# A change to a kernel

A Trainium2 kernel in raw Bass. Each change is traced through the code before it is run; then its result is given, and at the end why.

## The inputs

From the reference program:

~~~python
D_MODEL = 1024
BATCH = 1
SEQ = 256
DEPTH = 1
CHUNK = 64
MIX_WIDTH = D_MODEL
ATT_WIDTH = D_MODEL // 2
HD = 64
N_Q = ATT_WIDTH // HD
N_KV = 2
GROUP = N_Q // N_KV
ML_WIDTH = MIX_WIDTH - ATT_WIDTH
ML_H = 4
ML_D = ML_WIDTH // ML_H
CONV_W = 4
ROPE_THETA = 10000.0
ATT_Q_W = N_Q * HD
ATT_KV_W = N_KV * HD
IN_SIZES = (ATT_Q_W, ATT_KV_W, ATT_KV_W, ML_WIDTH, ML_WIDTH, ML_WIDTH, ML_WIDTH, ML_H, ML_H)
IN_WIDTH = ATT_Q_W + 2 * ATT_KV_W + 4 * ML_WIDTH + 2 * ML_H
N_MEM = 256
MEM_HEADS = 4
MEM_HD = D_MODEL // MEM_HEADS
N_EXPERTS = 32
TOP_K = 4
D_FF = D_MODEL
SWIGLU_LIMIT = 7.0
SWIGLU_ALPHA = 1.702
MOE_BLOCK = 256
DEEPNORM_ALPHA = (2.0 * DEPTH) ** 0.25
DEEPNORM_BETA = (8.0 * DEPTH) ** -0.25
LN_EPS = 1e-5
kernel_name = 'hybrid_swa_mlstm_moe_encoder_layer'
_drawn_inputs = setup_inputs
def setup_inputs(seed: int = 0) -> dict:
    key = jax.random.key(seed)
    ks = iter(jax.random.split(key, 32))
    nrm = lambda shape: jax.random.normal(next(ks), shape, jnp.float32)
    L = DEPTH
    beta = DEEPNORM_BETA
    col_scale = np.concatenate([
        np.ones(ATT_Q_W + ATT_KV_W), np.full(ATT_KV_W, beta),
        np.ones(2 * ML_WIDTH), np.full(ML_WIDTH, beta), np.ones(ML_WIDTH + 2 * ML_H)]).astype(np.float32)
    return {
        'x': nrm((BATCH, SEQ, D_MODEL)),
        'mem': nrm((BATCH, N_MEM, D_MODEL)),
        'w_in': nrm((L, D_MODEL, IN_WIDTH)) * (D_MODEL ** -0.5) * jnp.asarray(col_scale),
        'conv_w': nrm((L, CONV_W, 2 * ML_WIDTH)) * (CONV_W ** -0.5),
        'conv_b': 0.02 * nrm((L, 2 * ML_WIDTH)),
        'attn_sinks': 0.5 * nrm((L, N_Q)),
        'b_igate': 0.1 * nrm((L, ML_H)),
        'b_fgate': jnp.linspace(3.0, 6.0, ML_H)[None, :] + 0.1 * nrm((L, ML_H)),
        'mlstm_norm_w': 1.0 + 0.02 * nrm((L, ML_WIDTH)),
        'w_out': nrm((L, MIX_WIDTH, D_MODEL)) * (MIX_WIDTH ** -0.5) * beta,
        'ln1_g': 1.0 + 0.02 * nrm((L, D_MODEL)),
        'ln1_b': 0.02 * nrm((L, D_MODEL)),
        'w_cq': nrm((L, D_MODEL, D_MODEL)) * (D_MODEL ** -0.5),
        'w_ck': nrm((L, D_MODEL, D_MODEL)) * (D_MODEL ** -0.5),
        'w_cv': nrm((L, D_MODEL, D_MODEL)) * (D_MODEL ** -0.5) * beta,
        'w_co': nrm((L, D_MODEL, D_MODEL)) * (D_MODEL ** -0.5) * beta,
        'ln2_g': 1.0 + 0.02 * nrm((L, D_MODEL)),
        'ln2_b': 0.02 * nrm((L, D_MODEL)),
        'w_router': nrm((L, D_MODEL, N_EXPERTS)) * (D_MODEL ** -0.5),
        'b_router': 0.01 * nrm((L, N_EXPERTS)),
        'w_gu': nrm((L, N_EXPERTS, D_MODEL, 2 * D_FF)) * (D_MODEL ** -0.5) * beta,
        'b_gu': 0.02 * nrm((L, N_EXPERTS, 2 * D_FF)),
        'w_down': nrm((L, N_EXPERTS, D_FF, D_MODEL)) * (D_FF ** -0.5) * beta,
        'b_down': 0.02 * nrm((L, N_EXPERTS, D_MODEL)),
        'ln3_g': 1.0 + 0.02 * nrm((L, D_MODEL)),
        'ln3_b': 0.02 * nrm((L, D_MODEL)),
    }
def setup_inputs(seed=0):
    import zlib
    import numpy as np
    out = dict(_drawn_inputs(seed))
    spreads = {}
    factors = {'conv_b': 8.0,
     'attn_sinks': 56.068,
     'b_igate': 64.0,
     'mlstm_norm_w': 23.522,
     'b_router': 7.414,
     'b_gu': 8.0,
     'b_down': 6.277,
     'ln3_g': 8.03,
     'ln3_b': 7.986}
    for name, (base, spread) in spreads.items():
        noise = np.random.default_rng([zlib.crc32(name.encode()), seed]).standard_normal(out[name].shape)
        drawn = base * np.exp(spread * noise) if base else spread * noise
        out[name] = __import__('jax').numpy.asarray(drawn.astype(out[name].dtype))
    for name, factor in factors.items():
        out[name] = (out[name] * factor).astype(out[name].dtype)
    return out
~~~

## The kernel

This version passes the check below. Parts that the changes do not touch are left out, as marked.

~~~python
from contextlib import ExitStack
import concourse.bass as bass
from concourse import mybir
F32 = mybir.dt.float32
BF16 = mybir.dt.bfloat16
I32 = mybir.dt.int32
U32 = mybir.dt.uint32
ALU = mybir.AluOpType
ACT = mybir.ActivationFunctionType
AX_X = mybir.AxisListType.X
P = 128
D = 1024
SEQ = 256
TT = SEQ // P
KT = D // P
CHUNK = 64
NCHUNK = SEQ // CHUNK
HD = 64
# ... lines 19 to 27 left out
N_EXP = 32
TOP_K = 4
# ... lines 30 to 32 left out
DEEPNORM_ALPHA = 2.0 ** 0.25
# ... lines 34 to 41 left out
SLOTS = 32
GROUPS = P // SLOTS
Q = D // GROUPS
MAX_PASSES = N_EXP + (SEQ * TOP_K) // (SLOTS + 1) + 2
# ... lines 46 to 48 left out
SLOT = 4096
# ... lines 50 to 57 left out
UNIT_SLOT = [6, 4, 0, 8, 10, 2]
# ... lines 59 to 65 stand in the diff
def front_slot(piece):
    n = PIECES.index(piece)
    return n % FRONT_SLOTS, n // FRONT_SLOTS + (n % FRONT_SLOTS > 0)
def layer_program(nc, x, memT, x_kv, w_mq, w_in, conv_p, early, early_par, late, w_out, ln_p, ln2_cols, w_cq, w_ck, w_cv, w_co,
                  w_router, b_router, w_gu, b_gu, w_down, b_down, out):
    with ExitStack() as ctx:
        def sb(name, shape, dt=F32):
            return ctx.enter_context(nc.sbuf_tensor(name, shape, dt))
        def sem(name):
            return ctx.enter_context(nc.semaphore(name))
        ring = sb("ring", [P, RING * SLOT])
        res = sb("res", [P, TT, D])
# ... lines 78 to 86 stand in the diff
            return ring[:, i * SLOT:(i + 1) * SLOT]
# ... lines 88 to 97 left out
        tT = S11[:, 0:half].rearrange("p (k t) -> p k t", k=KT)
        lnp = S11[:, half:SLOT]
# ... lines 100 to 127 left out
        sinks, bgate, normw = (early_c[:, E_PAR:E_PAR + 8], early_c[:, E_PAR + 8:E_PAR + 16],
# ... lines 129 to 134 stand in the diff
        bdown3 = route_c[:, 0:4 * P].bitcast(BF16)
        iota = late_c[:, L_IOTA:L_IOTA + SLOTS]
        key_row = late_c[:, L_KEYROW:L_KEYROW + N_EXP]
        rank_at = late_c[:, L_RANK:L_RANK + N_EXP]
# ... lines 139 to 179 left out
        xg = wk[:, 0:256].rearrange("p (b g s) -> p b g s", b=2, g=GROUPS)
        xg_second = sm[:, 0:256].rearrange("p (b g s) -> p b g s", b=2, g=GROUPS)
# ... lines 182 to 189 left out
        sgm = wk[:, 1664:1664 + Q]
        actT = wk[:, 1920:1920 + 2 * P].rearrange("p (b g s) -> p b g s", b=2, g=GROUPS)
        bdown_parts = wk[:, 1152:1152 + D // 2].bitcast(BF16)
# ... lines 193 to 199 stand in the diff
        onehot = wk[:, 2176:2432].rearrange("p (j e) -> p j e", j=8)
# ... lines 201 to 203 left out
        own_count, keys, beaten, placed, pos_row, earlier, npass_row, npass_own = (wk[:, 512 + 32 * i:544 + 32 * i] for i in range(8))
# ... lines 205 to 213 left out
        first, last = wk[:, 2960:2961], wk[:, 2961:2962]
# ... lines 215 to 218 left out
        logits = wk[:, 3296:3360].rearrange("p (t e) -> p t e", t=TT)
        top8 = wk[:, 3104:3120].rearrange("p (t k) -> p t k", t=TT)
        idx8 = wk[:, 3120:3136].bitcast(U32).rearrange("p (t k) -> p t k", t=TT)
        eg = wk[:, 3144:3152].rearrange("p (t k) -> p t k", t=TT)
        rmax = wk[:, 3152:3154]
# ... lines 224 to 227 left out
        selm = wk[:, 3232:3296].rearrange("p (t e) -> p t e", t=TT)
# ... lines 229 to 244 left out
        asum = sm[:, 188:204].rearrange("p (t h) -> p t h", t=TT)
        asnk = sm[:, 204:220].rearrange("p (t h) -> p t h", t=TT)
        lst = sm[:, 220:244].rearrange("p (t c s) -> p t c s", t=TT, c=2)
        lag = sm[:, 244:248].rearrange("p (t s) -> p t s", t=TT)
# ... lines 249 to 259 stand in the diff
        sums_ready, third_ready, values_ready = sem("sums_ready"), sem("third_ready"), sem("values_ready")
# ... lines 261 to 267 left out
        router_landed, bdown_landed = sem("router_landed"), sem("bdown_landed")
        ln_landed = [sem(f"ln{i}_landed") for i in range(1, 4)]
# ... lines 270 to 281 left out
        var_ready, lnlog_ready, normed = sem("var_ready"), sem("lnlog_ready"), sem("normed")
# ... lines 283 to 285 left out
        rmax_ready, rexp_ready, sel_ready, rank_ready = sem("rmax_ready"), sem("rexp_ready"), sem("sel_ready"), sem("rank_ready")
        tables_ready = sem("tables_ready")
# ... lines 288 to 297 stand in the diff
        gcl_ready, sgm_ready, act_ready = sem("gcl_ready"), sem("sgm_ready"), sem("act_ready")
        scT_done, scT_ready, aT_done, aT_ready = sem("scT_done"), sem("scT_ready"), sem("aT_done"), sem("aT_ready")
        y_ready, scattered = sem("y_ready"), sem("scattered")
        xrows_ready, xgT_done = sem("xrows_ready"), sem("xgT_done")
# ... lines 302 to 305 left out
        weighted, spread_ready, scale_ready, shifted = sem("weighted"), sem("spread_ready"), sem("scale_ready"), sem("shifted")
        def columns(w, c0, n):
# ... lines 308 to 318 left out
        UNITS = ["akav", "mq", "mk", "aq", "ck0", "ck1", "cvA", "hmT", "pv",
# ... lines 320 to 323 left out
        taken = {u: pair_taken[i % 2] for i, u in enumerate(UNITS)}
        TAKEN_BEFORE = {u: sum(TAKES[w] for w in UNITS[i % 2:i:2]) for i, u in enumerate(UNITS)}
        def unit_banks(u):
            p_ = PAIR_COUNT[u][0]
            return psum[2 * p_], psum[2 * p_ + 1]
        def wait_unit(eng, u):
            eng.wait_ge(pair_ready[PAIR_COUNT[u][0]], PAIR_COUNT[u][1])
        def wait_piece_used(eng, piece):
# ... lines 332 to 343 left out
            else:
# ... lines 345 to 350 stand in the diff
            for i in range(HEAD):
                kk = slice(HEAD_K * i, HEAD_K * i + HEAD_K)
                sp.dma_start(head[:, kk, :], x_kv[:, kk, :]).then_inc(head_landed[i], 16)
            def load_piece(n, piece):
# ... lines 355 to 358 left out
                sp.dma_start(slot_view(s, width), columns(w, c0, width)).then_inc(slot_landed[s], 16)
# ... lines 360 to 373 left out
            def load_unit(e, u, i):
# ... lines 375 to 380 stand in the diff
                e, c = FILL_ORDER[n]
                s = chunk_slot(e, c)
                if n < RING:
# ... lines 384 to 391 left out
                    elif s == 10:
# ... lines 393 to 400 stand in the diff
                src = w_gu[bass.ds(e, 1), i].rearrange("o p n -> (o p) n") if i < 2 else w_down[bass.ds(e, 1)].rearrange("o p n -> (o p) n")
# ... lines 402 to 447 left out
            sp.dma_start(ln3p, ln_p[2:3].to_broadcast([P, 2 * D])).then_inc(ln_landed[2], 16)
            sp.wait_ge(last_ready, 1)
            sp.dma_start(out[P:2 * P, 0:512], res[:, 1, 0:512]).then_inc(stored, 16)
# ... lines 451 to 453 left out
            sp.dma_start(out[P:2 * P, 512:D], res[:, 1, 512:D]).then_inc(stored, 16)
            sp.wait_ge(final_ready, 2)
            sp.dma_start(out[0:P, 512:D], normal_rows[:, 512:D]).then_inc(stored, 16)
            sp.wait_ge(stored, 32 * TT)
        @block.gpsimd
        def _(pool):
            steps_done = [0]
            def link(ins):
                steps_done[0] += 1
                ins.then_inc(pool_step, 1)
                pool.wait_ge(pool_step, steps_done[0])
            nc.gpsimd.memset(ones, 1.0).then_inc(zero_done, 1)
# ... lines 466 to 471 stand in the diff
            pool.wait_ge(parts_ready, 1)
# ... lines 473 to 488 left out
            nc.gpsimd.memset(lnm, 0.0).then_inc(bdown_split, 1)
# ... lines 490 to 513 left out
            link(tt(values[1][0], values[1][1], stage4, add))
# ... lines 515 to 524 stand in the diff
        def _(pe):
            mm = nc.tensor.matmul
            def open_unit(u):
                i = UNITS.index(u)
                if i > 1:
                    wait_taken(pe, UNITS[i - 2])
                return unit_banks(u)
            def close_unit(u, ins):
                ins.then_inc(pair_ready[PAIR_COUNT[u][0]], 1)
# ... lines 534 to 562 left out
            for k in range(KT):
# ... lines 564 to 566 left out
                for t in range(TT):
                    ins = mm(b1[:, VG * t:VG * t + VG], xk[:, k, t * P:(t + 1) * P], w[:, k, P:KV_W], start=k == 0 and t == 0, stop=k == KT - 1,
                             skip_group_check=True)
# ... lines 570 to 747 left out
            pe.wait_ge(router_scaled, 1)
# ... lines 749 to 776 left out
            def transpose_half(t, i, bank):
                for k in range(4 * i, 4 * i + 4):
                    ins = nc.tensor.transpose(bank[:, (k % 4) * P:(k % 4) * P + P], res[:, t, k * P:(k + 1) * P], ident)
# ... lines 780 to 791 stand in the diff
# ... lines 792 to 804 left out
            close_unit("x2T0", transpose_half(0, 1, b[1]))
            pe.wait_ge(co_sums, 4)
            last_product(Y, by_k(attended[1][1]), co_t4)
# ... lines 808 to 827 stand in the diff
            mm(psum[4][:, 32:64], strict, selm[:, 1, :], start=False, stop=True).then_inc(rank_ready, 1)
            for t in range(TT):
                ins = mm(psum[7][:, 32:64], ones, selm[:, t, :], start=t == 0, stop=t == 1)
# ... lines 831 to 833 left out
            def strip(bank, g):
# ... lines 835 to 843 stand in the diff
                ins.then_inc(gath_done, 1)
            def transpose_gathered():
                for b in range(2):
                    ins = nc.tensor.transpose(psum[5][:, b * P:(b + 1) * P], xrows.rearrange("p (q b) -> p b q", b=2)[:, b, :], ident)
                ins.then_inc(xgT_done, 1)
            def scatter(end=False):
                for t in range(TT):
                    for d in range(2):
                        r = slice(64 * d, 64 * d + 64)
                        ins = mm(psum[2 * t + d][:], scatT[r, t * P:(t + 1) * P], ysb[r, :], start=False, stop=end,
                                 skip_group_check=True)
# ... lines 855 to 858 left out
            wait_taken(pe, "logit")
# ... lines 860 to 867 left out
            def gate_and_up(bank, rows, words, c):
                w = words.rearrange("p (j n) -> p j n", j=2)
                for kk in range(2):
                    for g in range(GROUPS):
                        ins = mm(hidden(bank, g), rows[:, kk, c, :], half_columns(w[:, kk, :], g), start=False, stop=2 * c + kk == KT - 1,
                                 skip_group_check=True)
# ... lines 874 to 1033 left out
            with pe.Fori(heavy_turn + 1, LOOPS - 1) as it:
                for u in range(UNROLL):
# ... lines 1036 to 1041 stand in the diff
                all_passes(LOOPS - 1, u, ending=u == UNROLL - 1)
            total = pe.snap(passes, min_val=1, max_val=MAX_PASSES)
            pe.wait_ge(y_ready, total + 1)
            pe.wait_ge(scT_ready, total + 1)
            scatter(end=True)
            shifts = ln3p[:, D:2 * D]
# ... lines 1048 to 1055 stand in the diff
        @block.scalar
        def _(act_e):
            steps_done = [0]
            af = nc.scalar.activation
            def link(ins):
                steps_done[0] += 1
                ins.then_inc(act_step, 1)
                act_e.wait_ge(act_step, steps_done[0])
            act_e.dma_start(convp[:], conv_p).then_inc(conv_landed, 16)
            act_e.wait_ge(head_landed[HEAD - 1], 16)
            act_e.dma_start(early_c[:, E_PAR:E_W], early_par.rearrange("(o n) -> o n", o=1).to_broadcast([P, E_W - E_PAR])).then_inc(par_landed, 16)
# ... lines 1067 to 1077 left out
            af(av[CHUNK:P, 2, :], vals[0:CHUNK, 1, :], ACT.Copy).then_inc(taken["akav"], 1)
            wait_taken(act_e, "akav")
            SWAP = [(32 * i, 32 * (i ^ 1)) for i in range(4)]
            for d, o in SWAP:
                af(akrot[d:d + 32, :], akT[o:o + 32, CHUNK:], ACT.Copy).then_inc(krot_ready, 1)
            act_e.wait_ge(slot_landed[front_slot("mq")[0]], 16)
            act_e.dma_start(late_c[:], late[:, 0:L_W]).then_inc(late_landed, 16)
            act_e.dma_start(strict, late[:, L_STRICT:L_STRICT + P]).then_inc(late_landed, 16)
            for i in range(3):
# ... lines 1087 to 1093 stand in the diff
            af(sigq[:, 4:8], mkT, ACT.Sigmoid).then_inc(sig_ready, 1)
            nc.scalar.preload_act_table_set(EXP_LN)
            def take_T(u, dst, which=(0, 1)):
                wait_unit(act_e, u)
                for i in which:
                    af(dst[:, 2 * i:2 * i + 2, :], unit_banks(u)[i][:].rearrange("p (m t) -> p m t", m=2), ACT.Copy).then_inc(taken[u], 1)
            take_T("aq", aqT)
            act_e.wait_ge(mask_ready, TT)
            for b, s in enumerate((0, 0, 1)):
                for h in range(ML_H):
                    row = psum[6][:, h * P:(h + 1) * P] if b == 1 else masked[:, s, h, :]
                    af(decay[:, b, h, :], row, ACT.Exp, bias=csrc[:, s, h:h + 1], scale=-1.0).then_inc(decay_ready, 1)
            act_e.wait_ge(fm_ready, 1)
            af(dmin, fm, ACT.Exp, scale=-1.0).then_inc(dmin_ready, 1)
            act_e.wait_ge(decay_ready, 12)
            wait_taken(act_e, "aq")
            for d, o in SWAP:
                af(qrot[d:d + 32], aqT[o:o + 32], ACT.Copy).then_inc(qrot_ready, 1)
# ... lines 1112 to 1115 left out
            def copy_values(t, bank):
                af(mv1[:, t, :, 0:P], bank[:].rearrange("p (h d) -> p h d", h=ML_H), ACT.Copy).then_inc(mo_copied, 1)
            act_e.wait_ge(mo_product, 1)
            af(sigo[:, 0, :], psum[2][:], ACT.Copy).then_inc(mo_copied, 1)
            for t in range(TT):
                act_e.wait_ge(sco_ready, t + 1)
                for i in range(2):
                    af(prob[:, t, 4 * i:4 * i + 4, :], psum[4 + 2 * t + i][:].rearrange("p (h k) -> p h k", h=4), ACT.Copy,
                       scale=float(HD) ** -0.5).then_inc(sco_read, 1)
# ... lines 1125 to 1154 left out
            def rstd(first, t):
                act_e.wait_ge(var_ready, first + t + 1)
                link(af(lnt[:, 8 + t:9 + t], lag[:, t, 1:2], ACT.Ln, bias=epsc))
                af(lrs[:, t:t + 1], lnt[:, 8 + t:9 + t], ACT.Exp, scale=-0.5).then_inc(lnlog_ready, 1)
            def take_transposed(u, t, halves):
                wait_unit(act_e, u)
                for i in halves:
                    af(tT[:, 4 * i:4 * i + 4, t * P:(t + 1) * P], unit_banks(u)[i][:].rearrange("p (k t) -> p k t", k=4), ACT.Copy).then_inc(taken[u], 1)
            act_e.wait_ge(wo_product, 4)
            act_e.dma_start(lnp, ln_p[0:1].to_broadcast([P, 2 * D])).then_inc(ln_landed[0], 16)
# ... lines 1165 to 1172 left out
            def copy_query(t, i, bank):
                af(queries[t][i], bank[:].rearrange("p (m t) -> p m t", m=4), ACT.Copy).then_inc(cq_copied, 1)
# ... lines 1175 to 1189 left out
            for h in range(MEM_H):
                act_e.wait_ge(cpT_ready, h + 1)
                af(cPT[:, :, h, :], psum[4 + h][:].rearrange("p (m t) -> p m t", m=2), ACT.Copy).then_inc(cpT_read, 1)
# ... lines 1193 to 1216 stand in the diff
            act_e.wait_ge(tables_ready, 1)
# ... lines 1218 to 1220 left out
            def sigmoid(j):
                act_e.wait_ge(gcl_ready, j + 1)
                af(sgm, gcl, ACT.Sigmoid, scale=SWIGLU_ALPHA).then_inc(sgm_ready, 1)
# ... lines 1224 to 1250 stand in the diff
                one_pass(j)
# ... lines 1252 to 1266 left out
            af(rstd_last, ident, ACT.Copy, scale=lrs[:, 0:1]).then_inc(spread_ready, 1)
            for i in range(2):
                act_e.wait_ge(shifted, i + 1)
                af(normal_rows[:, 512 * i:512 * i + 512], psum[6 + i][:], ACT.Copy).then_inc(final_ready, 1)
        @block.vector
        def _(dve):
            steps_done = [0]
            v = nc.vector
            def link(ins):
                steps_done[0] += 1
                ins.then_inc(dve_step, 1)
                dve.wait_ge(dve_step, steps_done[0])
            def bc(ap, shape):
                return ap.to_broadcast(shape)
# ... lines 1281 to 1379 left out
            for b in range(3):
# ... lines 1381 to 1390 stand in the diff
                    link(v.memset(prob[0:CHUNK, 0, :, 0:CHUNK], -BIG))
# ... lines 1392 to 1394 left out
                v.tensor_tensor(prob[:, t], prob[:, t], bc(amax[:, t].rearrange("p (h o) -> p h o", o=1), [P, N_Q, P]), ALU.subtract).then_inc(pmax_ready, 1)
# ... lines 1396 to 1402 left out
            for t in range(TT):
# ... lines 1404 to 1407 left out
                v.tensor_tensor(prob[:, t], prob[:, t], bc(asum[:, t].rearrange("p (h o) -> p h o", o=1), [P, N_Q, P]), ALU.mult).then_inc(prob_ready, 1)
            def add_values(t, bank):
                vals = mv1[:, t, :, 0:P]
                v.tensor_tensor(vals, vals, bank[:].rearrange("p (h d) -> p h d", h=ML_H), ALU.add).then_inc(mo_added, 1)
# ... lines 1412 to 1624 left out
            dve.wait_ge(co_added, 6)
# ... lines 1626 to 1633 stand in the diff
            dve.wait_ge(co_added, 8)
            link(half_statistics(1, 1))
            v.bn_aggr(lag[:, 1, :], lst[:, 1].rearrange("p c s -> p (c s)")).then_inc(var_ready, 1)
            dve.wait_ge(var_ready, TT + 2)
            dve.wait_ge(low_ready, 1)
# ... lines 1639 to 1650 stand in the diff
                ins = v.max(top8[:, t, :], logits[:, t, :])
            link(ins)
            link(v.memset(top8[:, :, TOP_K:8], 3.0e38))
            for t in range(TT):
# ... lines 1655 to 1671 stand in the diff
            count_row = psum[7][:, 32:64]
            link(v.tensor_tensor(steps, bc(count_row[:, 0:1], [P, SEQ // SLOTS]), thresholds, ALU.is_gt))
# ... lines 1674 to 1678 left out
            link(v.tensor_scalar(beaten, keys, key_own, None, ALU.is_gt))
# ... lines 1680 to 1690 stand in the diff
            halves = thresholds.rearrange("p (o i two) -> p o i two", o=1, two=2)
            v.tensor_tensor(steps_of[:, :, :, 0], bc(count_row.rearrange("p (e o) -> p e o", o=1), [P, N_EXP, SEQ // SLOTS // 2]),
                            bc(halves[:, :, :, 0], [P, N_EXP, SEQ // SLOTS // 2]), ALU.is_gt)
            link(v.tensor_tensor(steps_of[:, :, :, 1], bc(rounding.rearrange("p (e o) -> p e o", o=1), [P, N_EXP, SEQ // SLOTS // 2]),
# ... lines 1695 to 1715 left out
            v.tensor_scalar(nwt[:, 12:13], rel[:, 0:1], 0.0, None, ALU.mult).then_inc(y_ready, 1)
# ... lines 1717 to 1745 left out
            def passes_till(place, least):
# ... lines 1747 to 1753 stand in the diff
                    ins.then_inc(dve_step, 1)
                    dve.wait_ge(dve_step, j * STEPS + (loop_base + count[0]))
# ... lines 1756 to 1761 stand in the diff
                dve.wait_ge(sgm_ready, j + 1)
                chain(v.tensor_tensor(sgm, sgm, gcl, ALU.mult))
                v.scalar_tensor_tensor(out=act, in0=ucl, scalar=1.0, in1=sgm, op0=ALU.add, op1=ALU.mult).then_inc(act_ready, 1)
                dve.wait_ge(aT_done, j + 1)
                v.tensor_copy(actT, psum[4][:, 0:2 * P].rearrange("p (b g s) -> p b g s", b=2, g=GROUPS)).then_inc(aT_ready, 1)
                dve.wait_ge(scT_done, j + 1)
                dve.wait_ge(hot_ready, j + 2)
                mark_gates(chain)
# ... lines 1770 to 1788 stand in the diff
            tail = [0]
            def link(ins):
                tail[0] += 1
                ins.then_inc(tail_step, 1)
                dve.wait_ge(tail_step, tail[0])
            for t in range(TT):
# ... lines 1795 to 1798 left out
                v.bn_aggr(lag[:, t, :], lst[:, t].rearrange("p c s -> p (c s)")).then_inc(var_ready, 1)
            dve.wait_ge(ln_landed[2], 16)
# ... lines 1801 to 1807 left out
            newton(lrs, lag[:, :, 1], 2, nwt[:, 8:10]).then_inc(scale_ready, 1)
# ... lines 1809 to 1816 left out
def tables():
# ... lines 1818 to 1829 left out
    late = np.zeros((P, L_STRICT + P), f)
# ... lines 1831 to 1838 left out
    late[:, L_RANK:L_RANK + N_EXP] = np.array(RANK_AT, f)[None, :]
    late[:, L_THR:L_THR + SEQ // SLOTS] = np.arange(SEQ // SLOTS)[None, :] * SLOTS
    late[:, L_THR] = -1.0
    late[:, L_KEY] = np.tile(keys, GROUPS)
# ... lines 1843 to 1848 stand in the diff
    import numpy as np
    import concourse.bacc as bacc
    from concourse.bass_utils import run_bass_kernel_spmd
    early, late = tables()
# ... lines 1853 to 1860 left out
    arrays = {
        "x": lay(x[0]), "memT": lay(mem[0].T), "x_kv": x_kv, "w_mq": w_mq, "w_in": lay(w_in),
        "conv_p": lay(conv.reshape(CONV_W + 1, 8, P).transpose(2, 1, 0)),
        "early": early,
# ... lines 1865 to 1871 stand in the diff
    }
    arrays = {f"in_{k}": np.asarray(a) for k, a in arrays.items()}
# ... lines 1874 to 1879 left out
~~~

## The check

Each version is built for the chip and then run in the instruction-level simulator with its race detector on. The run must end, and the outputs must be finite and agree with the reference within bounds. A version can fail by a data race, a semaphore race, a deadlock, NaN or inf, wrong values, a read of memory that it has not written, or a refusal by the build. The simulator fills memory that was never written with NaN and refuses most reads of bytes that still belong to an earlier tile. The race detector takes semaphore waits and drains, with what follows from them, as order. Queue order serves between TensorE's matmuls and transposes, except in the row-tile case below; on another engine it does not order a compute instruction's write after an earlier compute instruction's read, whatever the distance. It also counts as data races, when nothing orders them, two engines on one PSUM bank and 32-partition quadrant, reads included; two matmuls from different row tiles of one tiling mode into one bank and quadrant; and two Pool instructions in which different Q7 cores both read or both write the same 16 partitions, the cores being counted from each operand's start partition. A wait on an engine's compute instruction covers its earlier compute instructions. Most reads of SBUF or PSUM bytes last written under another tensor's name are refused, padding included.

## Change 1, to the kernel above

~~~diff
--- before.py
+++ after.py
@@ -59,7 +59,7 @@
 FILL_ORDER = [(0, 2), (0, 0), (0, 1), (0, 4), (0, 5), (0, 3), (1, 1), (1, 2), (1, 0), (1, 4), (1, 5), (1, 3)]
 E_TRI, E_COS, E_SIN, E_NEG, E_POS, E_PAR = 0, 128, 384, 640, 768, 896
 E_W = E_PAR + 8 + 8 + ML_W
-L_ID, L_IOTA, L_KEYROW, L_RANK, L_THR, L_KEY, L_E, L_SEL, L_AID, L_W = 0, 128, 192, 224, 256, 264, 265, 266, 268, 396
+L_ID, L_IOTA, L_KEYROW, L_RANK, L_THR, L_KEY, L_E, L_SEL, L_AID, L_STACK, L_ALPHA, L_W = 0, 128, 192, 224, 256, 264, 265, 266, 268, 396, 428, 432
 L_STRICT = L_W
 ROWS = 3 * 8
 L_EVEN = L_STRICT + P
@@ -78,9 +78,10 @@
         late_c = sb("late_c", [P, L_W])
         route_c = sb("route_c", [P, 4 * P])
         brow = sb("brow", [P, N_EXP])
+        shift_rows = sb("shift_rows", [P, Q])
         convp = sb("convp", [P, 8, CONV_W + 1])
         bgu3 = sb("bgu3", [P, 2 * D_FF], BF16)
-        sm = sb("sm", [P, 400])
+        sm = sb("sm", [P, 318])
         wk = sb("wk", [P, 3424])
         psum = [ctx.enter_context(nc.psum_tensor(f"bank{i}", [P, 512], F32)) for i in range(8)]
         def slot_words(i):
@@ -129,6 +130,8 @@
                                early_c[:, E_PAR + 16:E_PAR + 16 + ML_W])
         ident = late_c[:, L_ID:L_ID + P]
         scaled_ident = late_c[:, L_AID:L_AID + P]
+        stack_ident = late_c[:, L_STACK:L_STACK + N_EXP]
+        alpha_of = late_c[:, L_ALPHA:L_ALPHA + GROUPS]
         first_sel = late_c[:, L_SEL:L_SEL + 1]
         ones, strict = route_c[:, 0:P], route_c[:, P:2 * P]
         router_w = route_c[:, 2 * P:4 * P].rearrange("p (k e) -> p k e", k=KT)
@@ -193,7 +196,7 @@
         bdown_raw, bdown_rest = S9[:, D:2 * D], S8[:, 0:D]
         bias_w = wk[:, 0:256].rearrange("p (k e) -> p k e", k=KT)
         router_sums, router_rows = wk[:, 256:320], wk[:, 320:384]
-        rstd_diag = wk[:, 1664:1664 + P]
+        router_strips = wk[:, 0:2 * P]
         others = wk[:, 448:512].rearrange("p (t e) -> p t e", t=TT)
         shift = wk[:, 384:448].rearrange("p (t e) -> p t e", t=TT)
         ysb = wk[:, 2176:2688]
@@ -249,11 +252,12 @@
         lrs = sm[:, 248:250]
         cmax = sm[:, 250:258]
         csum = sm[:, 258:266]
-        lnt = sm[:, 266:282]
-        nwt = sm[:, 282:298]
-        epsc = sm[:, 298:299]
-        ln2g, ln2b = sm[:, 300:300 + KT], sm[:, 308:308 + KT]
-        lnm = sm[:, 316:318]
+        lnt = sm[:, 266:276]
+        nwt = sm[:, 276:292]
+        epsc = sm[:, 292:293]
+        ln2g, ln2b = sm[:, 294:294 + KT], sm[:, 302:302 + KT]
+        shift_cols = sm[:, 310:318].rearrange("p (b g) -> p b g", b=2)
+        lnm = sm[:, 286:288]
         unit_landed = [sem(f"unit_landed{i}") for i in range(UNROLL * UNITS_PER_EXPERT)]
         slot_landed = {i: sem(f"slot_landed{i}") for i in (*range(FRONT_SLOTS), *range(FRONT_SLOTS, RING, 2))}
         cq_product, cq_sums, cq_copied, cq_added = sem("cq_product"), sem("cq_sums"), sem("cq_copied"), sem("cq_added")
@@ -288,10 +292,11 @@
         order_ready = sem("order_ready")
         co_product, co_sums, co_added = sem("co_product"), sem("co_sums"), sem("co_added")
         low_ready, low_taken = sem("low_ready"), sem("low_taken")
-        rstd_ready, x2_ready, router_scaled = sem("rstd_ready"), sem("x2_ready"), sem("router_scaled")
+        rstd_ready, router_scaled = sem("rstd_ready"), sem("router_scaled")
         osel_ready, bias_used = sem("osel_ready"), sem("bias_used")
         centred, scaled_rows, lnm_ready = sem("centred"), sem("scaled_rows"), sem("lnm_ready")
-        high_ready, high_taken = sem("high_ready"), sem("high_taken")
+        strips_done, strips_taken = sem("strips_done"), sem("strips_taken")
+        shift_zeroed, shift_landed = sem("shift_zeroed"), sem("shift_landed")
         bdown_split, bdown_moved = sem("bdown_split"), sem("bdown_moved")
         chunk_used = [sem(f"chunk_used{c}") for c in range(EXP_CHUNKS)]
         hot_ready, hotg_ready, gath_done, xg_ready = sem("hot_ready"), sem("hotg_ready"), sem("gath_done"), sem("xg_ready")
@@ -345,6 +350,7 @@
                 wait_unit(eng, piece)
         def wait_taken(eng, u):
             eng.wait_ge(taken[u], TAKEN_BEFORE[u] + TAKES[u])
+        logit_sums = psum[7][:, 2 * N_EXP:4 * N_EXP]
         block = ctx.enter_context(nc.Block())
         @block.sync
         def _(sp):
@@ -375,6 +381,9 @@
                 at = UNIT_SLOT[u * UNITS_PER_EXPERT + i] * SLOT
                 src = w_gu[bass.ds(e, 1), i].rearrange("o p n -> (o p) n") if i < 2 else w_down[bass.ds(e, 1)].rearrange("o p n -> (o p) n")
                 sp.dma_start(ring[:, at:at + 2 * SLOT], src).then_inc(unit_landed[u * UNITS_PER_EXPERT + i], 16)
+            sp.wait_ge(shift_zeroed, 1)
+            for i in range(GROUPS):
+                sp.dma_start(shift_rows[32 * i:32 * i + 1, :], ln_p[1:2, D + Q * i:D + Q * i + Q]).then_inc(shift_landed, 16)
             for n in range(UNROLL * EXP_CHUNKS):
                 if n == LATE_AT:
                     load_piece(PIECES.index(LATE_PIECE), LATE_PIECE)
@@ -393,8 +402,7 @@
                         sp.wait_ge(cpT_ready, MEM_H)
                     else:
                         wait_unit(sp, "logit")
-                        sp.wait_ge(x2_ready, 1)
-                        sp.wait_ge(high_ready, 1)
+                        sp.wait_ge(centred, 3)
                 load_piece_of_expert(e, c)
             def load_last_pieces(e, i, used):
                 at = UNIT_SLOT[UNITS_PER_EXPERT + i]
@@ -466,6 +474,7 @@
             nc.gpsimd.memset(av[0:CHUNK, 0, :], 0.0)
             nc.gpsimd.memset(akT[:, 0:CHUNK], 0.0)
             nc.gpsimd.memset(epsc, LN_EPS)
+            nc.gpsimd.memset(shift_rows[:], 0.0).then_inc(shift_zeroed, 1)
             nc.gpsimd.memset(mv1[:, :, :, P:P + 1], 1.0)
             nc.gpsimd.memset(bgu_raw, 0.0).then_inc(zero_done, 1)
             pool.wait_ge(bgu_landed, 48)
@@ -515,10 +524,6 @@
             link(tt(values[1][1], values[1][1], stage5, add))
             wait_taken(pool, "cvB2")
             tt(values[0][1], values[0][1], stage3, add).then_inc(values_ready, 1)
-            low_cols = res[:, 1, 0:512]
-            pool.wait_ge(ln_landed[1], 16)
-            pool.wait_ge(scaled_rows, 1)
-            nc.gpsimd.tensor_tensor(low_cols, low_cols, lnp[:, D:D + 512], ALU.add).then_inc(x2_ready, 1)
             pool.wait_ge(tables_ready, 1)
             nc.gpsimd.tensor_copy(bdown3, bdown_parts).then_inc(bdown_moved, 1)
         @block.tensor
@@ -780,12 +785,19 @@
                 return ins
             def router(t, i, bank):
                 for k in range(4 * i, 4 * i + 4):
-                    ins = mm(bank[:, t * N_EXP:(t + 1) * N_EXP], tT[:, k, t * P:(t + 1) * P], router_w[:, k, :], start=k == 0, stop=k == KT - 1)
+                    f = slice(N_EXP * (k % 4), N_EXP * (k % 4) + N_EXP)
+                    ins = mm(bank[f, 0:P], router_w[:, k, :], tT[:, k, t * P:(t + 1) * P], start=i == 0, stop=i == 1, skip_group_check=True)
                 return ins
+            def sum_strips(t):
+                pe.wait_ge(strips_taken, t + 1)
+                return mm(logit_sums[:, t * N_EXP:(t + 1) * N_EXP], router_strips[:, t * P:(t + 1) * P], stack_ident, start=True, stop=True)
             def open_sum(t, d):
                 mm(psum[2 * t + d][:], no_rows[:, 0:P], no_rows, start=True, stop=False, skip_group_check=True)
             def add_rows(t, d):
                 mm(psum[2 * t + d][:], scaled_ident, res[:, t, d * 512:(d + 1) * 512], start=False, stop=False, skip_group_check=True)
+                for i in range(2):
+                    mm(psum[2 * t + d][:, Q * i:Q * i + Q], alpha_of[:, 2 * d + i:2 * d + i + 1].to_broadcast([P, P]), shift_rows[:], start=False, stop=False,
+                       skip_group_check=True)
             last_product(X, by_k(attended[0][0]), co_quarter[0][0])
             wait_taken(pe, "oT1")
             last_product(Y, by_k(attended[0][1]), co_quarter[1][0])
@@ -808,20 +820,17 @@
             pe.wait_ge(co_added, 6)
             b = open_unit("x2T1")
             transpose_half(1, 0, b[0]).then_inc(low_ready, 1)
-            lg = open_unit("logit")[0]
-            router(0, 0, lg)
-            router(0, 1, lg)
+            lg = open_unit("logit")
+            router(0, 0, lg[0])
+            router(0, 1, lg[0]).then_inc(strips_done, 1)
             pe.wait_ge(co_added, 8)
             close_unit("x2T1", transpose_half(1, 1, b[1]))
             pe.wait_ge(low_taken, 1)
-            router(1, 0, lg)
+            router(1, 0, lg[1])
+            sum_strips(0)
             wait_taken(pe, "x2T1")
-            close_unit("logit", router(1, 1, lg))
-            mm(psum[5][:], ident, lnp[:, D + 512:2 * D], start=True, stop=False)
-            pe.wait_ge(spread_ready, 1)
-            pe.wait_ge(centred, 2)
-            mm(psum[5][:], rstd_diag, res[:, 1, 512:D], start=False, stop=True).then_inc(high_ready, 1)
-            pe.wait_ge(normed, TT + 1)
+            router(1, 1, lg[1]).then_inc(strips_done, 1)
+            close_unit("logit", sum_strips(1))
             pe.wait_ge(sel_ready, 1)
             mm(psum[4][:, 0:32], strict, selm[:, 0, :], start=True, stop=True)
             mm(psum[4][:, 32:64], ones, selm[:, 0, :], start=True, stop=False)
@@ -835,9 +844,8 @@
                 return psum[bank][SLOTS * g:SLOTS * g + SLOTS, :]
             def gather(first=False):
                 for t in range(TT):
-                    if first and t == 1:
-                        pe.wait_ge(x2_ready, 1)
-                        pe.wait_ge(high_taken, 1)
+                    if first:
+                        pe.wait_ge(scaled_rows, 2 * t + 1)
                     for g in range(GROUPS):
                         ins = mm(strip(6, g)[:, 0:Q], hot[:, t, :], res[:, t, Q * g:Q * g + Q],
                                  start=t == 0, stop=t == 1, skip_group_check=True)
@@ -1036,6 +1044,7 @@
                     all_passes(it, u)
             for u in range(UNROLL):
                 if u == UNROLL - 1:
+                    pe.wait_ge(shift_landed, 16 * GROUPS)
                     for t in range(TT):
                         for d in range(2):
                             add_rows(t, d)
@@ -1048,8 +1057,9 @@
             pe.wait_ge(ln_landed[2], 16)
             for i in range(2):
                 mm(psum[6 + i][:], ident, shifts[:, 512 * i:512 * i + 512], start=True, stop=False)
+            pe.wait_ge(xg_ready, total + 1)
             keep_warm(5)
-            pe.wait_ge(spread_ready, 2)
+            pe.wait_ge(spread_ready, 1)
             for i in range(2):
                 pe.wait_ge(weighted, i + 1)
                 mm(psum[6 + i][:], rstd_last, res[:, 0, 512 * i:512 * i + 512], start=False, stop=True).then_inc(shifted, 1)
@@ -1087,7 +1097,7 @@
                 act_e.dma_start(bgu_raw[N_EXP * i:N_EXP * (i + 1), :], b_gu).then_inc(bgu_landed, 16)
             act_e.dma_start(router_w, w_router.rearrange("(k p) n -> p k n", p=P)).then_inc(router_landed, 16)
             act_e.dma_start(brow[:], b_router.rearrange("(o n) -> o n", o=1).to_broadcast([P, N_EXP])).then_inc(router_landed, 16)
-            act_e.dma_start(sm[:, 300:300 + 2 * KT], ln2_cols).then_inc(router_landed, 16)
+            act_e.dma_start(sm[:, 294:294 + 3 * KT], ln2_cols).then_inc(router_landed, 16)
             wait_taken(act_e, "mq")
             af(sigq[:, 0:4], mqT, ACT.Sigmoid).then_inc(sig_ready, 1)
             wait_taken(act_e, "mk")
@@ -1193,24 +1203,26 @@
             take_T("oT0", tT[:, 0:4])
             take_T("oT1", tT[:, 4:8])
             act_e.wait_ge(co_product, 4)
-            act_e.dma_start(lnp, ln_p[1:2].to_broadcast([P, 2 * D])).then_inc(ln_landed[1], 16)
+            act_e.dma_start(lnp[:, 0:D], ln_p[1:2, 0:D].to_broadcast([P, D])).then_inc(ln_landed[1], 16)
             rstd(TT, 0)
             take_transposed("x2T0", 0, (0, 1))
             act_e.wait_ge(low_ready, 1)
             af(tT[:, 0:4, P:2 * P], unit_banks("x2T1")[0][:].rearrange("p (k t) -> p k t", k=4), ACT.Copy).then_inc(low_taken, 1)
-            rstd(TT, 1)
+            act_e.wait_ge(strips_done, 1)
+            af(router_strips[:, 0:P], unit_banks("logit")[0][:, 0:P], ACT.Copy).then_inc(strips_taken, 1)
             wait_unit(act_e, "x2T1")
             af(tT[:, 4:8, P:2 * P], unit_banks("x2T1")[1][:].rearrange("p (k t) -> p k t", k=4), ACT.Copy).then_inc(taken["x2T1"], 1)
-            act_e.wait_ge(centred, 1)
+            rstd(TT, 1)
+            act_e.wait_ge(strips_done, 2)
+            af(router_strips[:, P:2 * P], unit_banks("logit")[1][:, 0:P], ACT.Copy).then_inc(strips_taken, 1)
+            act_e.wait_ge(centred, 2)
             act_e.wait_ge(rstd_ready, 2)
+            af(res[:, 0, :], res[:, 0, :], ACT.Copy, scale=lrs[:, 0:1]).then_inc(scaled_rows, 1)
             af(res[:, 1, 0:512], res[:, 1, 0:512], ACT.Copy, scale=lrs[:, 1:2]).then_inc(scaled_rows, 1)
-            af(rstd_diag, ident, ACT.Copy, scale=lrs[:, 1:2]).then_inc(spread_ready, 1)
-            act_e.wait_ge(high_ready, 1)
-            af(res[:, 1, 512:D], psum[5][:], ACT.Copy).then_inc(high_taken, 1)
+            act_e.wait_ge(centred, 3)
+            af(res[:, 1, 512:D], res[:, 1, 512:D], ACT.Copy, scale=lrs[:, 1:2]).then_inc(scaled_rows, 1)
             act_e.wait_ge(gath_done, 1)
             af(xrows, psum[6][:, 0:Q], ACT.Copy).then_inc(xrows_ready, 1)
-            act_e.wait_ge(xgT_done, 1)
-            af(wk[:, 0:2 * P], psum[5][:, 0:2 * P], ACT.Copy).then_inc(xg_ready, 1)
             act_e.wait_ge(rmax_ready, 1)
             for t in range(TT):
                 af(eg[:, t, :], top8[:, t, 0:TOP_K], ACT.Exp, bias=rmax[:, t:t + 1], accum_out=rsum[:, t:t + 1]).then_inc(rexp_ready, 1)
@@ -1224,27 +1236,25 @@
             def gates(j):
                 act_e.wait_ge(scT_done, j + 1)
                 af(scatT, psum[7][:, 0:SEQ], ACT.Copy).then_inc(scT_ready, 1)
-            def gathered(j, columns):
+            def gathered(j):
                 act_e.wait_ge(gath_done, j + 1)
                 af(xrows, psum[6][:, 0:Q], ACT.Copy).then_inc(xrows_ready, 1)
-                act_e.wait_ge(xgT_done, j + 1)
-                af(columns, psum[5][:, 0:2 * P], ACT.Copy).then_inc(xg_ready, 1)
             def rows_out(j):
                 act_e.wait_ge(chunk_used[5], j + 1)
                 af(ysb, psum[7][:], ACT.Copy).then_inc(y_ready, 1)
             def one_pass(j):
                 sigmoid(j)
                 gates(j)
-                gathered(j + 1, wk[:, 0:2 * P])
+                gathered(j + 1)
                 rows_out(j)
             def two_passes(j):
-                gathered(j + 1, sm[:, 0:2 * P])
+                gathered(j + 1)
                 gates(j)
                 sigmoid(j)
                 sigmoid(j + 1)
                 rows_out(j)
                 gates(j + 1)
-                gathered(j + 2, wk[:, 0:2 * P])
+                gathered(j + 2)
                 rows_out(j + 1)
             till_first = passes_till(0, 1)
             with act_e.Fori(0, till_first) as j:
@@ -1381,10 +1391,9 @@
                 v.scalar_tensor_tensor(out=decay[:, b], in0=psum[5 + b][:].rearrange("p (h t) -> p h t", h=ML_H), scalar=float(P) ** -0.5,
                                        in1=decay[:, b], op0=ALU.mult, op1=ALU.mult).then_inc(wts_ready, 1)
             def newton(y, var, n, tmp):
-                link(v.tensor_tensor(tmp, y, y, ALU.mult))
-                link(v.scalar_tensor_tensor(out=tmp, in0=var, scalar=epsc, in1=tmp, op0=ALU.add, op1=ALU.mult))
-                link(v.tensor_scalar(tmp, tmp, -0.5, 1.5, ALU.mult, ALU.add))
-                return v.tensor_tensor(y, y, tmp, ALU.mult)
+                link(v.scalar_tensor_tensor(out=tmp, in0=var, scalar=epsc, in1=y, op0=ALU.add, op1=ALU.mult))
+                link(v.scalar_tensor_tensor(out=tmp, in0=tmp, scalar=-0.5, in1=y, op0=ALU.mult, op1=ALU.mult))
+                return v.scalar_tensor_tensor(out=y, in0=tmp, scalar=1.5, in1=y, op0=ALU.add, op1=ALU.mult)
             def window_softmax(t):
                 dve.wait_ge(sco_read, 2 * t + 2)
                 if t == 0:
@@ -1626,8 +1635,8 @@
             half_statistics(1, 0)
             wait_unit(dve, "x2T0")
             dve.wait_ge(ln_landed[1], 16)
-            link(v.scalar_tensor_tensor(out=res[:, 0, :], in0=res[:, 0, :], scalar=lag[:, 0, 0:1], in1=lnp[:, 0:D], op0=ALU.subtract, op1=ALU.mult))
-            v.scalar_tensor_tensor(out=res[:, 0, :], in0=res[:, 0, :], scalar=lrs[:, 0:1], in1=lnp[:, D:2 * D], op0=ALU.mult, op1=ALU.add).then_inc(normed, 1)
+            v.scalar_tensor_tensor(out=res[:, 0, :], in0=res[:, 0, :], scalar=lag[:, 0, 0:1], in1=lnp[:, 0:D], op0=ALU.subtract,
+                                   op1=ALU.mult).then_inc(centred, 1)
             dve.wait_ge(co_product, 7)
             dve.wait_ge(co_added, 7)
             add_product(1, 1, Y).then_inc(co_added, 1)
@@ -1639,12 +1648,13 @@
             v.scalar_tensor_tensor(out=res[:, 1, 0:512], in0=res[:, 1, 0:512], scalar=lag[:, 1, 0:1], in1=lnp[:, 0:512], op0=ALU.subtract,
                                    op1=ALU.mult).then_inc(centred, 1)
             fold(1)
-            wait_unit(dve, "x2T1")
-            v.scalar_tensor_tensor(out=res[:, 1, 512:D], in0=res[:, 1, 512:D], scalar=lag[:, 1, 0:1], in1=lnp[:, 512:D], op0=ALU.subtract,
-                                   op1=ALU.mult).then_inc(centred, 1)
+            def add_shift(j, columns):
+                dve.wait_ge(xgT_done, j + 1)
+                v.tensor_tensor(columns, psum[5][:, 0:2 * P].rearrange("p (b g s) -> p b g s", b=2, g=GROUPS),
+                                bc(shift_cols.rearrange("p b (g o) -> p b g o", o=1), [P, 2, GROUPS, SLOTS]), ALU.add).then_inc(xg_ready, 1)
             wait_unit(dve, "logit")
             for t in range(TT):
-                v.scalar_tensor_tensor(out=logits[:, t, :], in0=unit_banks("logit")[0][:, t * N_EXP:(t + 1) * N_EXP], scalar=lrs[:, t:t + 1], in1=shift[:, t, :],
+                v.scalar_tensor_tensor(out=logits[:, t, :], in0=logit_sums[:, t * N_EXP:(t + 1) * N_EXP], scalar=lrs[:, t:t + 1], in1=shift[:, t, :],
                                        op0=ALU.mult, op1=ALU.add).then_inc(taken["logit"], 1)
             wait_taken(dve, "logit")
             for t in range(TT):
@@ -1655,17 +1665,13 @@
                 ins = v.match_replace(others[:, t, :], top8[:, t, :], logits[:, t, :], -3.0e38)
             link(ins)
             v.tensor_tensor(selm, others, logits, ALU.not_equal).then_inc(sel_ready, 1)
-            for t in range(TT):
-                ins = v.max_index(idx8[:, t, :], top8[:, t, :], logits[:, t, :])
-            link(ins)
-            v.tensor_scalar(rmax, top8[:, :, 0], -1.0, None, ALU.mult).then_inc(rmax_ready, 1)
+            wait_unit(dve, "x2T1")
+            v.scalar_tensor_tensor(out=res[:, 1, 512:D], in0=res[:, 1, 512:D], scalar=lag[:, 1, 0:1], in1=lnp[:, 512:D], op0=ALU.subtract,
+                                   op1=ALU.mult).then_inc(centred, 1)
             dve.wait_ge(rank_ready, 1)
             rank = psum[4][:, 0:64].rearrange("p (t e) -> p t e", t=TT)
             link(v.tensor_tensor(hot, bc(rank[:, :, 0:1], [P, TT, SLOTS]), bc(iota.rearrange("p (o s) -> p o s", o=1), [P, TT, SLOTS]), ALU.is_equal))
             v.tensor_tensor(hot, hot, bc(selm[:, :, 0:1], [P, TT, SLOTS]), ALU.mult).then_inc(hot_ready, 1)
-            v.tensor_tensor(onehot.rearrange("p (t k) e -> p t k e", t=TT),
-                            bc(iota[:, 0:N_EXP].rearrange("p (o q e) -> p o q e", o=1, q=1), [P, TT, TOP_K, N_EXP]),
-                            bc(idx8[:, :, 0:TOP_K].rearrange("p t (k o) -> p t k o", o=1), [P, TT, TOP_K, N_EXP]), ALU.is_equal)
             link(v.tensor_copy(dest, rank))
             v.memset(nwt[:, 14:15], 0.0).then_inc(aT_ready, 1)
             dve.wait_ge(rank_ready, 2)
@@ -1680,11 +1686,19 @@
             link(v.reduce_sum(rank_own, beaten, AX_X))
             link(v.scalar_tensor_tensor(out=placed, in0=rank_at, scalar=rank_own, in1=iota[:, 0:N_EXP], op0=ALU.is_equal, op1=ALU.mult))
             link(v.reduce_sum(pos, placed, AX_X))
+            add_shift(0, xg)
             link(v.transpose(pos_row, bc(pos, [P, N_EXP])))
             link(v.scalar_tensor_tensor(out=placing[:, 2, :], in0=pos_row, scalar=e_col, in1=iota[:, 0:N_EXP], op0=ALU.is_equal, op1=ALU.mult))
             link(v.reduce_sum(at_place[:, 2:3], placing[:, 2, :], AX_X))
             link(v.transpose(placed_rows[:, 2 * N_EXP:3 * N_EXP], bc(at_place[0:N_EXP, 2:3], [N_EXP, N_EXP])))
             v.tensor_copy(eid_i[0:1, :], placed_rows[0:1, 2 * N_EXP:3 * N_EXP]).then_inc(order_ready, 1)
+            for t in range(TT):
+                ins = v.max_index(idx8[:, t, :], top8[:, t, :], logits[:, t, :])
+            link(ins)
+            v.tensor_scalar(rmax, top8[:, :, 0], -1.0, None, ALU.mult).then_inc(rmax_ready, 1)
+            v.tensor_tensor(onehot.rearrange("p (t k) e -> p t k e", t=TT),
+                            bc(iota[:, 0:N_EXP].rearrange("p (o q e) -> p o q e", o=1, q=1), [P, TT, TOP_K, N_EXP]),
+                            bc(idx8[:, :, 0:TOP_K].rearrange("p t (k o) -> p t k o", o=1), [P, TT, TOP_K, N_EXP]), ALU.is_equal)
             link(v.tensor_scalar(rounding, pos_row, float(HEAVY_AT), float(SLOTS), ALU.is_equal, ALU.mult))
             link(v.tensor_tensor(rounding, rounding, count_row, ALU.add))
             steps_of = over.rearrange("p e (i two) -> p e i two", two=2)
@@ -1747,7 +1761,7 @@
                 return dve.value_load(cum_i[0:1, place:place + 1], min_val=least, max_val=MAX_PASSES - N_EXP + least)
             STEPS = 7
             loop_base = steps_done[0]
-            def one_pass(j, bank=4):
+            def one_pass(j, bank=4, columns=None):
                 count = [0]
                 def chain(ins):
                     count[0] += 1
@@ -1756,6 +1770,8 @@
                 dve.wait_ge(gath_done, j + 1)
                 mark_tokens(chain)
                 sum_tokens()
+                if columns is not None:
+                    add_shift(j + 1, columns)
                 dve.wait_ge(chunk_used[3], j + 1)
                 v.tensor_scalar(gcl, psum[bank][:, 0:Q], LIMIT, None, ALU.min).then_inc(gcl_ready, 1)
                 chain(v.tensor_scalar(ucl, psum[bank][:, Q:2 * Q], LIMIT, -LIMIT, ALU.min, ALU.max))
@@ -1770,19 +1786,21 @@
                 dve.wait_ge(bias_used, j + 1)
                 mark_expert(chain)
                 assert count[0] == STEPS
+                if columns is None:
+                    add_shift(j + 1, xg)
             till_first = passes_till(0, 1)
             with dve.Fori(0, till_first) as j:
                 one_pass(j)
             till_second = passes_till(1, 3)
             with dve.Fori(till_first, till_second, 2) as j:
-                one_pass(j)
+                one_pass(j, columns=xg_second)
                 one_pass(j + 1, bank=6)
             till_heavy = passes_till(HEAVY_AT - 1, HEAVY_AT + 1)
             with dve.Fori(till_second, till_heavy) as j:
                 one_pass(j)
             past_heavy = passes_till(HEAVY_AT, HEAVY_AT + 3)
             with dve.Fori(till_heavy, past_heavy, 2) as j:
-                one_pass(j)
+                one_pass(j, columns=xg_second)
                 one_pass(j + 1, bank=6)
             with dve.Fori(past_heavy, passes_till(N_EXP - 1, N_EXP + 2)) as j:
                 one_pass(j)
@@ -1843,6 +1861,8 @@
     late[:, L_E] = np.tile(e, GROUPS)
     late[0:3 * N_EXP:N_EXP, L_SEL] = 1.0
     late[:, L_AID:L_AID + P] = np.eye(P) * DEEPNORM_ALPHA
+    late[:, L_STACK:L_STACK + N_EXP] = np.tile(np.eye(N_EXP), (GROUPS, 1))
+    late[np.arange(GROUPS) * SLOTS, L_ALPHA + np.arange(GROUPS)] = DEEPNORM_ALPHA
     return early, late
 def kernel(x, mem, w_in, conv_w, conv_b, attn_sinks, b_igate, b_fgate, mlstm_norm_w, w_out, ln1_g, ln1_b, w_cq, w_ck, w_cv, w_co,
            ln2_g, ln2_b, w_router, b_router, w_gu, b_gu, w_down, b_down, ln3_g, ln3_b):
@@ -1865,7 +1885,8 @@
         "early_par": np.concatenate([attn_sinks[0], b_igate[0], b_fgate[0], mlstm_norm_w[0]]),
         "late": late, "w_out": lay(w_out[0]),
         "ln_p": np.stack([np.concatenate([ln1_g[0], ln1_b[0]]), np.concatenate([ln2_g[0], ln2_b[0]]), np.concatenate([ln3_g[0], ln3_b[0]])]),
-        "ln2_cols": np.concatenate([ln2_g[0].reshape(KT, P).T, ln2_b[0].reshape(KT, P).T], axis=1),
+        "ln2_cols": np.concatenate([ln2_g[0].reshape(KT, P).T, ln2_b[0].reshape(KT, P).T,
+                                    ln2_b[0].reshape(GROUPS, P, 2).transpose(1, 2, 0).reshape(P, KT)], axis=1),
         "w_cq": lay(w_cq[0]), "w_ck": lay(w_ck[0]), "w_cv": lay(w_cv[0]), "w_co": lay(w_co[0]),
         "w_router": lay(w_router[0]), "b_router": lay(b_router[0]), "w_gu": lay(w_gu[0].reshape(N_EXP, 2, 2, P, 2, 2 * D_FF).transpose(0, 1, 3, 2, 4, 5).reshape(N_EXP, 2, P, 2 * SLOT)), "b_gu": lay(b_gu[0]),
         "w_down": lay(w_down[0].reshape(N_EXP, 2, 2, P, 2, D).transpose(0, 3, 1, 2, 4, 5).reshape(N_EXP, P, 2 * SLOT)), "b_down": lay(b_down[0]),
~~~

### Trace

1. Hunks in order.
- Constants: `L_STACK`=396, `L_ALPHA`=428, `L_W`=432.
- New `shift_rows` [128,256]; `sm` shrinks to 318.
- Views `stack_ident`, `alpha_of`.
- `rstd_diag` becomes `router_strips` = wk 0:256.
- `sm` relaid: `lnt` 266:276, `nwt` 276:292, `epsc` 292, `ln2g/b` 294:310, `shift_cols` 310:318, `lnm` 286:288.
- Semaphores `x2_ready`, `high_*` out; `strips_*`, `shift_*` in.
- `logit_sums` = psum[7] columns 64:128.
- SP: four DMAs into `shift_rows`; slot reload waits `centred` 3.
- Pool: memset of `shift_rows`; `low_cols` add removed.
- PE: router operands swapped, `sum_strips`, two extra matmuls in `add_rows`, psum[5] block removed, gather waits, `shift_landed`, `xg_ready`, `spread_ready` 1.
- ACT: wider `ln2_cols` DMA, half `lnp` DMA, strip copies, three scalings, psum[5] copies removed.
- DVE: `newton` rewritten, single centring of tile 0, `add_shift`, third centring moved, `max_index`/`rmax`/`onehot` moved later.
- Tables and host arrays.

2. Layout. Does `lnm` collide inside `nwt`? `nwt` index 10:12 is sm 286:288. Printed users take 8:10, 12:13 and 14:15, so they miss it. Other users are left out. `lnt[:, 8 + t:9 + t]` reaches index 9 of 10. The `ln2_cols` DMA covers 294:318, 24 columns, matching the host array. Space grows by 1024 + 144 − 328 = 840 bytes per partition; the total cannot be formed.

3. `shift_rows`. Pool zeroes it, SP waits `shift_zeroed` 1, and four DMAs fill partitions 0, 32, 64, 96. PE waits `shift_landed` 64, the full count. In `add_rows`, column g=2d+i of `alpha_of` holds alpha only at partition 32g, so columns 256g:256g+256 gain alpha·ln2_b. The other partitions give 0. The lhsT has a free step of 0; the Trainium skill does not say whether a stationary operand may have one. Its page "TensorE: Matmul & The Clock Gate" lists a fast-load column step range that includes 0.

4. Router. lhsT `router_w[:, k, :]` is [128,32], rhs is [128,128], and the output is `bank[f, 0:P]` at partitions 0/32/64/96. For i=0, k=0..3 each start in their own quadrant. For i=1, k=4..7 accumulate there. The Trainium skill, "PSUM — Partial Sum Buffer", makes groups in different quadrants of one bank independent. `sum_strips` computes out[tok,e] = Σ_g strips[32g+e,tok], which is the full sum over k. Its two groups are single matmuls on disjoint columns, so the second start clears bits and leaves data.

5. Which banks does "logit" own? It is opened after "x2T1", so the two use opposite pairs among banks 0-3, and bank 7 lies outside both. `lg[1]` is covered by `open_unit`. ACT's copy of `lg[0]` follows `strips_done` 1 while PE writes `lg[1]`, another bank. The last earlier reader of psum[7] printed is ACT's `cPT` copy (h=3), which precedes ACT's later increments that PE awaits. X and Y are defined in lines left out.

6. psum[7] afterwards. DVE reads `logit_sums` after `wait_unit(dve, "logit")`. PE writes columns 32:64 after `sel_ready` 1, which DVE raises after `wait_taken(dve, "logit")`. No two engines meet on the bank.

7. `router_strips` aliases `bias_w`, wk 0:256. The readers of `bias_w` are left out. The product with the router weights follows `router_scaled`, far earlier in PE order, and `strips_done` covers earlier PE work. The next writer is `add_shift(0, xg)`, behind `xgT_done` 1, which PE raises after `sum_strips(1)`.

8. `centred`. All three increments are on DVE: tile 0, tile 1 low, tile 1 high. ACT waits 2, then scales `res[:, 0, :]` and tile 1 low; it waits 3 for the high half. PE transposes of tile 0 are covered by DVE's `wait_unit(dve, "x2T0")`, and those of tile 1 by `low_ready` and `wait_unit(dve, "x2T1")`. Is `lrs[:, 0:1]` final? `rstd_ready` 2 is raised in `fold`, left out, and already guarded `lrs[:, 1:2]`. SP's reload now waits `centred` 3, the last read of `lnp`. ACT's last read of `tT`'s slot is not at issue, since PE's logit close follows `wait_taken(pe, "x2T1")`.

9. Gather. At t=0 it waits `scaled_rows` 1 (tile 0), and at t=1 it waits 3 (all). All increments come from ACT. The dropped `normed` wait guarded tile 0, now covered by `scaled_rows` 1.

10. Cycle test. DVE: sel_ready, centred 3, rank wait, hot_ready, ..., `add_shift(0)` needs `xgT_done` 1. That needs ACT's `xrows` copy, which needs `gath_done` 1, which needs `hot_ready` and `scaled_rows` 3. None of these needs later DVE work. ACT waits `rmax_ready` only after the `xrows` copy. PE lines between rank and first gather are left out, and a wait there on `tables_ready` would close a cycle; nothing printed shows one.

11. Loop trips. Single pass j=0: `add_shift(1, xg)` at the end; `xg` readers of pass 0 are covered by DVE's `chunk_used[3]` wait. The psum[5] overwrite for gather 2 needs `xg_ready` 2; PE must already have waited it before pass 1's gate products. Pair at j: `add_shift(j+1, xg_second)` comes before `chunk_used[3]` j+1, matching ACT's order, where `gathered(j + 1)` came first. Gather j+1 needs marks that precede it on DVE. `add_shift(j+2, xg)` comes at the end of pass j+1, after `chunk_used[3]` j+2. If PE transposes j+2 before reading `xg_ready` j+2, order would fail, but pass j+1's products wait it first as before. Each pass adds exactly 1, so the final count is total+1, which PE's new wait meets before `keep_warm(5)`.

12. `xg_second` is sm 0:256 and holds `lag`/`lrs`, as before. Its writer is now DVE. `shift_cols` at 310 lies outside. ACT's last `lrs` read precedes `scaled_rows` 3, hence the gather, hence `xgT_done`. `add_shift` has one PSUM input and one SBUF input, which is legal. Layout: xrows[32g+s, 2q+b] transposes to [q,(b,g,s)], feature 256g+2q+b. The host array `reshape(4,128,2).transpose(1,2,0)` gives [q,b,g], which agrees.

13. Neighbours on DVE. `add_shift(0)` is unlinked, but the next ops touch `pos_row` and `placing`. Moved `onehot` follows the linked `max_index`. Its writes to wk 2176:2432 are covered by later links.

14. `newton`: tmp=(var+eps)·y, then tmp=−0.5·tmp·y, then y=(tmp+1.5)·y. This is the same step. `spread_ready` loses its first increment and the printed wait drops from 2 to 1. Other users of `normed` are left out.

15. No printed line yields a fault. The riskiest new access is DVE's read of psum[5] in `add_shift` inside the loops. It is closed in front by `dve.wait_ge(xgT_done, j + 1)` and at the tail by `pe.wait_ge(xg_ready, total + 1)`. The residual risks are a race in unseen PE loop lines and a refusal of the broadcast lhsT. The forecast is a pass.

Verdict before the run: it passes the check (chance of passing: 62 in 100).

### Result

The version passed the check.

## Why change 1 passed

A near version failed with a data race:

~~~text
PsumBankConflict: PSUM bank conflict (core 0): PE WRITE(bank0) and the earlier PE WRITE(bank0) both use PSUM bank 0, partitions 0-31, and nothing orders them: the earlier instruction is PE instruction #4258 and engine PE is only synchronized with PE instructions through #4236. PSUM collision: two Tensor Engine matmuls from different row tiles (stationary operands at SBUF partitions 0 and 32, tiling mode 32x128) write the same PSUM bank quadrant (partitions 0-127 and 0-127) without ordering. The PE array runs different row tiles of one tiling mode concurrently; on trn2 this is NRT error 1004 (PSUM_COLLISION) at 4 or more fp32 columns per matmul and silently wrong sums at 1-2 columns.
[cut]
~~~

From that version to this one (the hunks that bear on the fault; 3 others are left out):

~~~diff
--- before.py
+++ after.py
@@ -132,5 +132,5 @@
         scaled_ident = late_c[:, L_AID:L_AID + P]
         stack_ident = late_c[:, L_STACK:L_STACK + N_EXP]
-        alpha_col = late_c[:, L_ALPHA:L_ALPHA + 1]
+        alpha_of = late_c[:, L_ALPHA:L_ALPHA + GROUPS]
         first_sel = late_c[:, L_SEL:L_SEL + 1]
         ones, strict = route_c[:, 0:P], route_c[:, P:2 * P]
@@ -381,4 +382,5 @@
                 src = w_gu[bass.ds(e, 1), i].rearrange("o p n -> (o p) n") if i < 2 else w_down[bass.ds(e, 1)].rearrange("o p n -> (o p) n")
                 sp.dma_start(ring[:, at:at + 2 * SLOT], src).then_inc(unit_landed[u * UNITS_PER_EXPERT + i], 16)
+            sp.wait_ge(shift_zeroed, 1)
             for i in range(GROUPS):
                 sp.dma_start(shift_rows[32 * i:32 * i + 1, :], ln_p[1:2, D + Q * i:D + Q * i + Q]).then_inc(shift_landed, 16)
@@ -473,4 +475,5 @@
             nc.gpsimd.memset(akT[:, 0:CHUNK], 0.0)
             nc.gpsimd.memset(epsc, LN_EPS)
+            nc.gpsimd.memset(shift_rows[:], 0.0).then_inc(shift_zeroed, 1)
             nc.gpsimd.memset(mv1[:, :, :, P:P + 1], 1.0)
             nc.gpsimd.memset(bgu_raw, 0.0).then_inc(zero_done, 1)
@@ -794,6 +797,5 @@
                 mm(psum[2 * t + d][:], scaled_ident, res[:, t, d * 512:(d + 1) * 512], start=False, stop=False, skip_group_check=True)
                 for i in range(2):
-                    r = slice(64 * d + 32 * i, 64 * d + 32 * i + 1)
-                    mm(psum[2 * t + d][:, Q * i:Q * i + Q], alpha_col[r, :].to_broadcast([1, P]), shift_rows[r, :], start=False, stop=False,
+                    mm(psum[2 * t + d][:, Q * i:Q * i + Q], alpha_of[:, 2 * d + i:2 * d + i + 1].to_broadcast([P, P]), shift_rows[:], start=False, stop=False,
                        skip_group_check=True)
             last_product(X, by_k(attended[0][0]), co_quarter[0][0])
@@ -1860,5 +1863,5 @@
     late[:, L_AID:L_AID + P] = np.eye(P) * DEEPNORM_ALPHA
     late[:, L_STACK:L_STACK + N_EXP] = np.tile(np.eye(N_EXP), (GROUPS, 1))
-    late[:, L_ALPHA] = DEEPNORM_ALPHA
+    late[np.arange(GROUPS) * SLOTS, L_ALPHA + np.arange(GROUPS)] = DEEPNORM_ALPHA
     return early, late
 def kernel(x, mem, w_in, conv_w, conv_b, attn_sinks, b_igate, b_fgate, mlstm_norm_w, w_out, ln1_g, ln1_b, w_cq, w_ck, w_cv, w_co,
~~~

The exposed place is the pair of new matmuls in `add_rows`, which both write `psum[2 * t + d]`. The rule is in the message and in the Trainium skill, "PSUM — Partial Sum Buffer": TensorE writes from different row tiles of one tiling mode into one bank and quadrant collide unless software orders them. That is error 1004 at 4 or more fp32 columns, and these write Q = 256.

The near version sliced both operands with `r = slice(64 * d + 32 * i, 64 * d + 32 * i + 1)`. For t = 0, d = 0 that gives partitions 0 and 32, both into bank 0, with no wait between them. This matches the message's "SBUF partitions 0 and 32, tiling mode 32x128", so #4258 is likely the i = 0 matmul.

The passing version uses `alpha_of[:, 2 * d + i:2 * d + i + 1].to_broadcast([P, P])` against `shift_rows[:]`. All 128 rows start at partition 0, so there is one row tile and queue order serves. The table picks the row, with alpha only at partition 32g of column g. The 124 unloaded partitions are now read, so `memset(shift_rows[:], 0.0)` and `sp.wait_ge(shift_zeroed, 1)` define them ahead of the four DMAs; dropping these was not run. The simulator pass settles nothing about the chip.

The trace in hindsight. The forecast was right, but the trace missed the row-tile risk. Step 3 closed the values and the zeroing in `add_rows` without asking about row tiles, and step 15 ranked the psum[5] read as riskiest.

Step 8 is false at "ACT's last read of `tT`'s slot": ACT's copies write `tT`, and PE reads it. Step 12 is false at "ACT's last `lrs` read": the tail reads `lrs[:, 0:1]` again for `rstd_last`. Step 3's fast-load citation does not apply, because `alpha_of` is fp32.

Steps 5, 7, 8, 10, 11 and 14 rested on left-out lines. The result settles, for build and simulator, the step-0 stationary operand, the feared `tables_ready` cycle and the loop races.

To carry over. When a change adds consecutive matmuls into one PSUM bank, compute each stationary operand's start partition and row count: slices from different row tiles of one tiling mode that write the same quadrant need a wait, an explicit drain or separate banks. Where full-height operands with a selector column are used instead, check who writes the partitions that are newly read.
